# A change to a kernel

A Trainium2 kernel in raw Bass. Each change is traced through the code before it is run; then its result is given, and at the end why.

## The inputs

From the reference program:

~~~python
D_MODEL = 1024
BATCH = 1
SEQ = 2048
DEPTH = 1
SSM_WIDTH = D_MODEL // 2
SSM_GROUP = 16
SSM_GROUPS = SSM_WIDTH // SSM_GROUP
SSM_STATE = 64
SB_HEAD_DIM = 64
SB_WIDTH = D_MODEL // 2
SB_HEADS = SB_WIDTH // SB_HEAD_DIM
MIX_WIDTH = SSM_WIDTH + SB_WIDTH
IN_WIDTH = SSM_WIDTH + 3 * SB_WIDTH
Q_BLOCK = 128
MEM_LEN = 256
XA_HEADS = 4
XA_HEAD_DIM = 128
XA_WIDTH = XA_HEADS * XA_HEAD_DIM
D_FF = 4 * D_MODEL
NORM_EPS = 1e-6
DT_MIN = 1e-3
DT_MAX = 1e-1
kernel_name = "hymba_s5_stickbreaking_block"
_drawn_inputs = setup_inputs
def setup_inputs(seed: int = 0) -> dict:
    key = jax.random.key(seed)
    ks = jax.random.split(key, 32)
    def nrm(k, shape, scale):
        return jax.random.normal(k, shape, jnp.float32) * scale
    def gain(k, shape):
        return 1.0 + 0.01 * jax.random.normal(k, shape, jnp.float32)
    L = DEPTH
    n = jnp.arange(SSM_STATE, dtype=jnp.float32)
    return {
        "x": nrm(ks[0], (BATCH, SEQ, D_MODEL), 1.0),
        "mem": nrm(ks[1], (BATCH, MEM_LEN, D_MODEL), 1.0),
        "g_mix": gain(ks[2], (L, D_MODEL)),
        "w_in": nrm(ks[3], (L, D_MODEL, IN_WIDTH), D_MODEL ** -0.5),
        "ssm_a_re": -0.5 + 0.01 * jax.random.normal(ks[4], (L, SSM_GROUPS, SSM_STATE), jnp.float32),
        "ssm_a_im": jnp.pi * n + 0.01 * jax.random.normal(ks[5], (L, SSM_GROUPS, SSM_STATE), jnp.float32),
        "ssm_log_dt": jax.random.uniform(ks[6], (L, SSM_GROUPS), jnp.float32, math.log(DT_MIN), math.log(DT_MAX)),
        "ssm_b_re": nrm(ks[7], (L, SSM_GROUPS, SSM_STATE, SSM_GROUP), (2 * SSM_GROUP) ** -0.5),
        "ssm_b_im": nrm(ks[8], (L, SSM_GROUPS, SSM_STATE, SSM_GROUP), (2 * SSM_GROUP) ** -0.5),
        "ssm_c_re": nrm(ks[9], (L, SSM_GROUPS, SSM_GROUP, SSM_STATE), 0.5),
        "ssm_c_im": nrm(ks[10], (L, SSM_GROUPS, SSM_GROUP, SSM_STATE), 0.5),
        "ssm_d": nrm(ks[11], (L, SSM_WIDTH), 1.0),
        "ssm_w_glu": nrm(ks[12], (L, SSM_WIDTH, SSM_WIDTH), SSM_WIDTH ** -0.5),
        "sb_g_q": gain(ks[13], (L, SB_HEAD_DIM)),
        "sb_g_k": gain(ks[14], (L, SB_HEAD_DIM)),
        "g_out_ssm": gain(ks[15], (L, SSM_WIDTH)),
        "g_out_sb": gain(ks[16], (L, SB_WIDTH)),
        "w_out": nrm(ks[17], (L, MIX_WIDTH, D_MODEL), MIX_WIDTH ** -0.5),
        "g_xa": gain(ks[18], (L, D_MODEL)),
        "g_mem": gain(ks[19], (L, D_MODEL)),
        "xa_w_q": nrm(ks[20], (L, D_MODEL, XA_WIDTH), D_MODEL ** -0.5),
        "xa_w_kv": nrm(ks[21], (L, D_MODEL, 2 * XA_WIDTH), D_MODEL ** -0.5),
        "xa_g_q": gain(ks[22], (L, XA_HEAD_DIM)),
        "xa_g_k": gain(ks[23], (L, XA_HEAD_DIM)),
        "xa_w_o": nrm(ks[24], (L, XA_WIDTH, D_MODEL), XA_WIDTH ** -0.5),
        "g_mlp": gain(ks[25], (L, D_MODEL)),
        "w_up": nrm(ks[26], (L, D_MODEL, D_FF), D_MODEL ** -0.5),
        "w_down": nrm(ks[27], (L, D_FF, D_MODEL), D_FF ** -0.5),
    }
def setup_inputs(seed=0):
    import zlib
    import numpy as np
    out = dict(_drawn_inputs(seed))
    spreads = {}
    factors = {'g_mix': 6.438,
     'ssm_a_re': 8.0,
     'sb_g_q': 8.0,
     'sb_g_k': 8.0,
     'g_out_ssm': 8.0,
     'g_out_sb': 8.0,
     'g_xa': 8.0,
     'g_mem': 8.0,
     'xa_g_q': 8.0,
     'xa_g_k': 8.0,
     'g_mlp': 7.411}
    for name, (base, spread) in spreads.items():
        noise = np.random.default_rng([zlib.crc32(name.encode()), seed]).standard_normal(out[name].shape)
        drawn = base * np.exp(spread * noise) if base else spread * noise
        out[name] = __import__('jax').numpy.asarray(drawn.astype(out[name].dtype))
    for name, factor in factors.items():
        out[name] = (out[name] * factor).astype(out[name].dtype)
    return out
~~~

## The kernel

This version passes the check below. Parts that the changes do not touch are left out, as marked.

~~~python
import math
from contextlib import ExitStack, contextmanager
from concourse import mybir
F32 = mybir.dt.float32
F32R = mybir.dt.float32r
BF16 = mybir.dt.bfloat16
I32 = mybir.dt.int32
ALU = mybir.AluOpType
ACT = mybir.ActivationFunctionType
AX_X = mybir.AxisListType.X
P = 128
BANK = 512
D_MODEL = 1024
SEQ = 2048
SSM_WIDTH = 512
# ... lines 16 to 18 left out
HEADS = 8
HEAD = 64
SB_WIDTH = HEADS * HEAD
# ... lines 22 to 27 left out
KC = D_MODEL // P
SUB = P // SSM_GROUP
CHUNKS = SEQ // SUB
DMA = 16
class Tally:
    def __init__(self, sem, per, lead=2):
        self.sem, self.per, self.lead = sem, per, lead
    def start(self, eng):
        eng.sem_inc(self.sem, self.per * self.lead)
    def at(self, step, k):
        return step * self.per + (self.lead * self.per + k)
@contextmanager
def semaphores(nc, prefix):
    used = []
    def sem(name):
        used.append(nc.alloc_semaphore(name=prefix + name))
        return used[-1]
    yield sem
    nc.clear_and_free_semaphores(used)
    nc.all_engine_barrier()
class Chain:
    def __init__(self, eng, sem):
        self.eng, self.sem, self.base, self.n = eng, sem, 0, 0
    def begin(self, base):
        self.base, self.n = base, 0
# ... lines 53 to 89 left out
    def __init__(self, sem, small, spare, early, a_re, a_im, log_dt, b_re, b_im, c_re, c_im):
        G, PC, C = SSM_GROUPS, SSM_STATE, SSM_GROUP
        self.G, self.PC = G, PC
        self.a, self.log_dt, self.b, self.c = (a_re, a_im), log_dt, (b_re, b_im), (c_re, c_im)
        self.sem = sem
        self.params_in = sem("params_in")
        flat = spare[:, :, :].rearrange("p a f -> p (a f)")
        self.b_in = flat[:, 0:2 * G * C].rearrange("p (x g c) -> p x g c", x=2, c=C)
        self.c_rows = flat[:, 2 * G * C:2 * G * C + 12 * PC].rearrange("p (s x q) -> p s x q", s=4, x=3)
        self.a_rows = flat[0:G, 2 * G * C + 12 * PC:2 * G * C + 16 * PC].rearrange("p (x y q) -> p x y q", x=2, y=2)
        self.dt = small[:, 3 * P:3 * P + G]
        self.sgn = small[:, 3 * P + G:3 * P + G + 1]
        places = early[:, :, :].rearrange("p a f -> p (a f)")
        self.used = 0
        def home(*shape):
            size = math.prod(shape)
            place = places[:, self.used:self.used + size]
            self.used += size
            return place
        self.lam = home(2, G).rearrange("p (x g) -> p x g", g=G)
        self.num = home(16, G).rearrange("p (n g) -> p n g", g=G)
        self.abar = home(2, G).rearrange("p (x g) -> p x g", g=G)
        self.coef = home(2, G).rearrange("p (x g) -> p x g", g=G)
        self.pw = home(SUB + 1, 2, G).rearrange("p (n x g) -> p n x g", x=2, g=G)
        self.rho = home(G)
        self.turn8, self.turn64, self.turn128 = [home(2, G).rearrange("p (x g) -> p x g", g=G) for _ in range(3)]
        self.unit = home(4, G).rearrange("p (n g) -> p n g", g=G)
        later = home(2, G, C)
        self.cross = later[:, 0:2 * SUB * G].rearrange("p (n x g) -> p n x g", x=2, g=G)
        self.bb = later.rearrange("p (x g c) -> p x g c", x=2, c=C)
        self.swap = home(P)
        self.gm_raw = home(P)[0:KC, :]
# ... lines 122 to 162 left out
        G, pw, cross = self.G, self.pw, self.cross
# ... lines 164 to 178 left out
        for part, src in enumerate(self.a):
# ... lines 180 to 186 left out
        for part, src in enumerate((self.c[0], self.c[1], self.c[0])):
            sp.dma_start(self.c_rows[:, :, part, :], src.rearrange("(s g) c p -> (g c) s p", s=4)).then_inc(self.params_in, DMA)
def input_projection(nc, spare, early, scan, x, g_mix, w_in, g_q, g_k, u_dram, q_dram, k_dram, v_dram):
    ROWS = 256
    STEPS = SEQ // ROWS
    with ExitStack() as ctx:
        def sb(name, shape, dt=F32):
            return ctx.enter_context(nc.sbuf_tensor("p_" + name, shape, dt))
        def ps(name, shape):
            return ctx.enter_context(nc.psum_tensor("p_" + name, shape, F32))
        sem = ctx.enter_context(semaphores(nc, "p_"))
# ... lines 198 to 206 left out
        raw = sb("raw", [P, 2, 1024])
        w_raw = [raw[:, 0, :], raw[:, 1, :], spare[:, 0, :], spare[:, 1, :]]
        RAW = len(w_raw)
# ... lines 210 to 227 left out
        w_split = sem("w_split")
        x_loaded = [sem(f"x_loaded{j}") for j in range(2)]
        dve_chain = sem("dve_chain")
        w_hi_ready = sem("w_hi_ready")
# ... lines 232 to 321 left out
        def _(pool):
# ... lines 323 to 329 left out
            def body(c, b, more):
                for m in range(4):
                    pool.wait_ge(qk_normed.sem, qk_normed.at(c, m + 1))
                    view = qn[:, m % 2, :].rearrange("p (h d) -> p h d", h=HEADS)
                    gain = gq_row[:, m // 2, None, :].to_broadcast([P, HEADS, HEAD])
# ... lines 335 to 414 left out
        def _(dve):
# ... lines 416 to 442 left out
            def norm_qk(c, j):
# ... lines 444 to 448 left out
                for n in (2 * j, 2 * j + 1):
                    dve.wait_ge(qk_turned.sem, qk_turned.at(c - 1, n + 3) if n < 2 else qk_turned.at(c, n - 1))
                    scale = qstat[:, 2, (n % 2) * HEADS:(n % 2 + 1) * HEADS]
# ... lines 452 to 493 left out
        def _(pe):
# ... lines 495 to 517 left out
            def rows_product(c, b, n):
# ... lines 519 to 522 left out
                rows = slice(j * P, (j + 1) * P)
# ... lines 524 to 569 left out
def W_PIECE(n):
    part = (n // 4 + 1) % 4
# ... lines 572 to 583 left out
def stick_breaking(nc, q_dram, k_dram, v_dram, yt_dram, ahead):
    BLOCKS = SEQ // P
    HALF = SEQ // 2
    STEPS = HEADS // 2
# ... lines 588 to 590 left out
    SLOTS = [(s, a, *u) for s in range(STEPS) for u in UNITS for a in range(2)]
    N = len(SLOTS)
    PER_STEP = N // STEPS
    ZS, ONS, WS, WTS = 5, 6, 6, 8
    LEAD, TURN_LAG, ACT_LAG, DVE_LAG, GATHER_LAG, Y_LAG = 4, 3, 7, 5, 7, 9
    with ExitStack() as ctx:
# ... lines 597 to 605 stand in the diff
        never16 = sb("never16", [P, P], BF16)
        yt = sb("yt", [P, 4, BANK])
        on = [sb(f"on{b}", [P, WIDE]) for b in range(ONS)]
        left = [[sb(f"left{a}{b}", [P, SEQ + 1]) for b in range(2)] for a in range(2)]
        w = [sb(f"w{b}", [P, WIDE]) for b in range(WS)]
        wt = [sb(f"wt{b}", [P, WIDE // P, P]) for b in range(WTS)]
        one = sb("one", [P, 1])
        z_ps = [ctx.enter_context(nc.psum_tensor(f"a_ps_z{b}", [P, WIDE], F32)) for b in range(ZS)]
# ... lines 614 to 626 stand in the diff
        scanned = sem("scanned")
        weighed = sem("weighed")
        turned = sem("turned")
# ... lines 630 to 633 left out
        groups = [(m, t0, min(4, (s[4] - s[3]) // P - t0)) for m, s in enumerate(SLOTS)
                  for t0 in range(0, (s[4] - s[3]) // P, 4)]
        first_group = [next(i for i, g in enumerate(groups) if g[0] == m) for m in range(N)] + [len(groups)]
        by_act = [g % 3 != 2 for g in range(len(groups))]
# ... lines 638 to 643 stand in the diff
                eng.wait_ge(of, count)
        def wait_gathered(eng, slots):
            wait(eng, pairs_gathered, (slots + 1) // 2)
# ... lines 647 to 649 left out
        def load_begin(eng, a, cols, done_q, done_k):
            eng.dma_start(q2[a][:, cols].bitcast(F32), q_dram[a, :, cols]).then_inc(done_q, DMA)
            for dst, part in ((k2_hi[a][0], 0), (k2_lo[a][0], 1)):
                for copy in range(2):
                    eng.dma_start(dst[copy * HEAD:(copy + 1) * HEAD, cols].bitcast(F32),
                                  k_dram[a, part * HEAD:(part + 1) * HEAD, cols]).then_inc(done_k, DMA)
        @block.sync
        def _(sp):
            def load_half(s, half):
                cols = slice(half * HALF, (half + 1) * HALF)
                r = (2 * s + half) % 3
                if s > 0:
                    scores_of_q = final_slot[(s - 1) * BLOCKS + (BLOCKS // 2 - 1 if half == 0 else BLOCKS - 1)] + 1
                    wait(sp, scored, scores_of_q)
                for a in range(2):
                    sp.dma_start(q2[a][:, cols].bitcast(F32), q_dram[2 * s + a, :, cols]).then_inc(q_loaded[half], DMA)
                step_out = s - 1 if half else s - 2
                wait(sp, scored, (step_out + 1) * PER_STEP)
                for a in range(2):
                    for dst, part in ((k2_hi[a][r], 0), (k2_lo[a][r], 1)):
                        for copy in range(2):
                            sp.dma_start(dst[copy * HEAD:(copy + 1) * HEAD, :].bitcast(F32),
                                         k_dram[2 * s + a, part * HEAD:(part + 1) * HEAD, cols]).then_inc(k_loaded[half], DMA)
# ... lines 673 to 677 left out
            def store_half(s, half):
                for part in (2 * half, 2 * half + 1):
                    wait(sp, y_copied, (s * BLOCKS + (part + 1) * 4) // 2)
                    sp.dma_start(yt_dram[s * P:(s + 1) * P, part * BANK:(part + 1) * BANK], yt[:, part, :]
                                 ).then_inc(y_stored[part], DMA)
# ... lines 683 to 687 left out
            for a in range(2):
                load_begin(sp, a, slice(BANK, HALF), q_loaded[0], k_loaded[0])
            load_half(0, 1)
            ahead.load_first(sp, ahead_loaded)
            for s in range(STEPS):
                store_half(s, 0)
                if s + 1 < STEPS:
                    load_half(s + 1, 0)
# ... lines 696 to 706 stand in the diff
            pool.wait_ge(constants, 2)
            pool.tensor_copy(ident16[:, :], ident[:, :]).then_inc(constants, 1)
            pool.memset(never16[:, :], 0.0).then_inc(constants, 1)
            pool.wait_ge(constants, 4)
            pool.affine_select(out=never16[:, :], in_=never16[:, :], compare_op=ALU.is_gt, fill=-1e30, base=0,
                               pattern=[[-1, P]], channel_multiplier=1).then_inc(constants, 1)
            for m, (s, a, i, k0, k1, first, last) in enumerate(SLOTS):
                at = SEQ - (i + 1) * P
# ... lines 715 to 721 left out
        def _(act):
            load_begin(act, 1, slice(0, BANK), begin_loaded[1], begin_loaded[1])
            def sigmoids(m):
                s, a, i, k0, k1, first, last = SLOTS[m]
                z = z_ps[m % ZS][:, 0:k1 - k0]
                act.wait_ge(scored, m + 1)
                if m >= ONS:
                    act.wait_ge(weighed, m - ONS + 1)
                act.activation(on[m % ONS][:, 0:k1 - k0], z, ACT.Sigmoid, scale=SCALE).then_inc(sig_on, 1)
                act.activation(z, z, ACT.Sigmoid, scale=-SCALE).then_inc(sig_off, 1)
            def copies(m):
                for g in range(first_group[m], first_group[m + 1]):
                    if by_act[g]:
                        _, t0, n = groups[g]
                        act.wait_ge(turned, g + 1)
# ... lines 737 to 747 stand in the diff
                for b in range(2):
                    dve.memset(left[a][b][:, SEQ:SEQ + 1], 1.0).then_inc(ones_ready, 1)
            dve.memset(one[:, :], 1.0).then_inc(ones_ready, 1)
            dve.wait_ge(ones_ready, 5)
            def scan(m):
                s, a, i, k0, k1, first, last = SLOTS[m]
                at = SEQ - (i + 1) * P
# ... lines 755 to 772 left out
            def copy_y(m):
                s, a, i, k0, k1, first, last = SLOTS[m]
                if last and a == 1 and i % 2:
                    part = i // 4
                    two = slice((i % 4 - 1) * P, (i % 4 + 1) * P)
# ... lines 778 to 783 stand in the diff
                if DVE_LAG <= m < N + DVE_LAG:
# ... lines 785 to 790 stand in the diff
            def score(m):
                s, a, i, k0, k1, first, last = SLOTS[m]
                if s == 0 and i == 0:
# ... lines 794 to 814 left out
                mm.then_inc(scored, 1)
# ... lines 816 to 851 left out
def ssm_scan(nc, small, scan, u_dram, y_dram, mem, g_mem, w_kv, g_q, g_k, kt_dram, mv_dram):
# ... lines 853 to 856 left out
    LO = 64
# ... lines 858 to 860 left out
    with ExitStack() as ctx:
        def sb(name, shape, dt=F32):
            return ctx.enter_context(nc.sbuf_tensor("s_" + name, shape, dt))
        def ps(name, shape):
            return ctx.enter_context(nc.psum_tensor("s_ps_" + name, shape, F32))
        sem = scan.sem
# ... lines 867 to 886 left out
        part = [sb(f"part{level}", [P, 2, 2, 2, LO << level]) for level in range(2)]
# ... lines 888 to 959 left out
        y_stored = [sem(f"y_stored{i}") for i in range(2)]
# ... lines 961 to 1045 left out
        def _(act):
# ... lines 1047 to 1057 left out
            for j in range(MT):
                act.wait_ge(mem_turned, j + 1)
                for k in range(KC):
                    act.activation(memt[:, k, j * P:(j + 1) * P], turned_mem[j][k // 4][:, k % 4 * P:(k % 4 + 1) * P], ACT.Copy,
                                   scale=gm_col[:, k:k + 1]).then_inc(mem_copied, 1)
# ... lines 1063 to 1104 left out
            for i in range(MT * H):
                act.activation(kn[:, i, :], key_ps[i // H][:, i % H * XA_HEAD:(i % H + 1) * XA_HEAD], ACT.Copy,
                               scale=kstat[:, 2, i:i + 1]).then_inc(keys_normed, 1)
# ... lines 1108 to 1111 left out
            for i in range(2):
                act.activation(kt[:, 2 * i:2 * i + 2, :], turned_keys[i][:, :].rearrange("p (h m) -> p h m", h=2), ACT.Copy,
                               scale=gains[:, 2:3]).then_inc(kv_copied, 1)
# ... lines 1115 to 1362 left out
class MixInputs:
    ROWS = 512
    TILES = ROWS // P
    NF = SSM_WIDTH // P
# ... lines 1367 to 1374 stand in the diff
        self.w_raw = h_raw[:, :self.RAW, :]
        self.xt = h_raw[:, self.RAW:self.RAW + self.TILES, :]
        self.ys = self.xt[:, self.FIRST_ROWS:, :].rearrange("p b (o r) -> p (b o) r", o=2)
# ... lines 1378 to 1383 stand in the diff
        src, dst = ((self.u_dram, self.u), (self.y_ssm_dram, self.y))[which]
        for f in range(self.NF):
            sp.dma_start(dst[:, f, :].rearrange("p (l n) -> p l n", l=SUB),
                         src[f * P:(f + 1) * P, :, c * self.NCH:(c + 1) * self.NCH]).then_inc(done, DMA)
    def load_x(self, sp, c, j, done):
        row = c * self.ROWS + j * P
        sp.dma_start(self.xt[:, j, :], self.x[row:row + P, :]).then_inc(done, DMA)
    def load_weights(self, sp, n, done):
        m = n - self.W_SB
# ... lines 1393 to 1397 left out
        sp.dma_start(self.raw(n), src).then_inc(done, DMA)
    def load_first(self, sp, done):
# ... lines 1400 to 1404 left out
        for n in range(self.RAW):
            self.load_weights(sp, n, done)
        for j in range(self.FIRST_ROWS):
            self.load_x(sp, 0, j, done)
# ... lines 1409 to 1415 stand in the diff
    AHEAD = 3
    def __init__(self, sem, small, h_raw, hv_u, x1_dram, w_q):
        self.sem, self.x1_dram, self.w_q = sem, x1_dram, w_q
        self.ident = small[:, P:2 * P]
        self.first_stat = small[:, 3 * P + 64:3 * P + 68]
        self.hv_u = hv_u
        self.ident_ready = sem("ident_ready")
        self.g_loaded = sem("g_loaded")
        self.w_hi_ready = sem("w_hi_ready")
        self.w_split = sem("w_split")
        self.first_normed = sem("first_normed")
        self.w_raw = h_raw[:, :self.RAW, :]
        self.xt = h_raw[:, self.RAW:self.RAW + self.TILES, :]
        self.w_loaded = [sem(f"w_loaded{i}") for i in range(self.RAW)]
        self.x_loaded = [sem(f"x_loaded{i}") for i in range(self.TILES)]
        self.x1_stored = sem("x1_stored")
    def raw(self, n):
        return self.w_raw[:, n % self.RAW, :].rearrange("p (o f) -> p o f", o=2)
    def place(self, hv_rest, g_row):
        self.g_row = g_row
        four = "p a (b q) -> p (a b) q"
        self.glu_hi, self.glu_lo, self.ys_hi = (hv_rest[:, 2 * i:2 * i + 2, :].rearrange(four, b=2) for i in range(3))
        self.wq_parts = self.hv_u[:, :, :].rearrange(four, b=2), self.ys_hi
        self.wq_lo = hv_rest[:, 0:4, :].rearrange(four, b=2)
    def wq_hi(self, k, count):
        return self.wq_parts[k // 4][:, k % 4:k % 4 + count, :]
    def load_weights(self, sp, n):
        src = self.w_q[2 * n * P:(2 * n + 2) * P, :].rearrange("(o p) f -> p o f", p=P)
        sp.dma_start(self.raw(n), src).then_inc(self.w_loaded[n], DMA)
    def load_x(self, sp, t):
        sp.dma_start(self.xt[:, t % self.TILES, :], self.x1_dram[t * P:(t + 1) * P, :]
                     ).then_inc(self.x_loaded[t % self.TILES], DMA)
def mix_heads(nc, first, yt_dram, x1_dram, cross, g_xa):
    ROWS, TILES, NF, RAW = first.ROWS, first.TILES, first.NF, first.RAW
    W_SB, W_GLU = first.W_SB, first.W_GLU
    STEPS = SEQ // ROWS
    PRODUCTS = 2 * TILES
    with ExitStack() as ctx:
        def sb(name, shape, dt=F32):
            return ctx.enter_context(nc.sbuf_tensor("m_" + name, shape, dt))
        def ps(name, shape):
            return ctx.enter_context(nc.psum_tensor("m_ps_" + name, shape, F32))
# ... lines 1458 to 1465 stand in the diff
        gate = cross.g_row[:, :].rearrange("p (b r) -> p b r", b=2)
        y2 = sb("y2", [P, NF, ROWS])
        y2_sq = sb("y2_sq", [P, NF, ROWS])
        y2_hi = sb("y2_hi", [P, NF, ROWS], F32R)
        y2_lo = sb("y2_lo", [P, NF, ROWS], F32R)
# ... lines 1471 to 1478 stand in the diff
        mix_ps = [ps(f"mix{i}", [P, D_MODEL]) for i in range(2)]
        glu_ps = [ps(f"glu{i}", [P, BANK]) for i in range(2)]
        sum_ps = ps("sum", [P, BANK])
# ... lines 1482 to 1489 stand in the diff
        ys_loaded = sem("ys_loaded")
        skipped = Tally(sem("skipped"), NF)
# ... lines 1492 to 1502 left out
        ys_squared = Tally(sem("ys_squared"), NF)
        y2_folded = Tally(sem("y2_folded"), 2)
# ... lines 1505 to 1512 stand in the diff
        ACT_TALLIES = [gelued, g_high, gated, y2_squared, y2_high, ys_squared, ys_high]
        DVE_TALLIES = [skipped, y2_ready, y2_low, y2_normed, ys_normed, ys_low, added]
        PE_TALLIES = [glued, y2_summed, ys_summed, made]
# ... lines 1516 to 1529 stand in the diff
                tally.start(sp)
            sp.sem_inc(uy_loaded, 2 * NF * DMA)
            for done in w_loaded + x_loaded[:first.FIRST_ROWS] + [ys_loaded]:
# ... lines 1533 to 1537 left out
            def load_ys(c):
                if c == 1:
                    sp.wait_ge(w_split, W_PIECES)
                else:
                    sp.wait_ge(ys_squared.sem, ys_squared.at(c - 1, NF))
                    sp.wait_ge(ys_high.sem, ys_high.at(c - 1, NF))
                    sp.wait_ge(ys_low.sem, ys_low.at(c - 1, NF))
                sp.dma_start(ys[:, :, :], yt_dram[:, c * ROWS:(c + 1) * ROWS].rearrange("(f p) r -> p f r", p=P)
                             ).then_inc(ys_loaded, DMA)
            def load_x(c, j):
# ... lines 1548 to 1553 stand in the diff
            sp.wait_ge(ys_high.sem, ys_high.at(0, NF))
            sp.wait_ge(ys_low.sem, ys_low.at(0, NF))
            for j in range(first.FIRST_ROWS, TILES):
                first.load_x(sp, 0, j, x_loaded[j])
            for c in range(STEPS):
                more = c + 1 < STEPS
                if more:
                    load_uy(c + 1)
                    load_ys(c + 1)
                else:
                    sp.wait_ge(ys_high.sem, ys_high.at(c, NF))
                    sp.wait_ge(ys_low.sem, ys_low.at(c, NF))
# ... lines 1566 to 1615 left out
        def _(act):
            for tally in ACT_TALLIES:
                tally.start(act)
            def gelus(c):
# ... lines 1620 to 1624 left out
                for f in range(NF):
                    act.wait_ge(gelued.sem, gelued.at(c, f + 1))
                    act.wait_ge(glued.sem, glued.at(c - 1, NF))
                    act.activation(g_hi[:, f, :], g[:, f, :], ACT.Copy).then_inc(g_high.sem, 1)
            def gated_high(c, f):
# ... lines 1630 to 1634 left out
                act.activation(y2_hi[:, f, :], y2[:, f, :], ACT.Copy).then_inc(y2_high.sem, 1)
# ... lines 1636 to 1642 left out
            def highs_ys(c, src, count):
                act.wait_ge(ys_loaded, count)
                act.wait_ge(made.sem, made.at(c - 1, TILES))
                for f in range(NF):
                    act.activation(ys_hi[:, f, :], src[:, f, :], ACT.Copy).then_inc(ys_high.sem, 1)
            def split(n):
                act.wait_ge(w_loaded[n % RAW], (n // RAW + 1) * DMA)
                hi, lo, k = w_piece(n)
                if k is None:
                    act.activation(hi, raw(n), ACT.Copy).then_inc(w_hi_ready, 1)
# ... lines 1653 to 1661 stand in the diff
            gelus(0)
            for n in range(W_SB + W_GLU, W_PIECES):
                split(n)
            act.wait_ge(w_split, W_PIECES)
            def body(c, more):
                for f in range(NF):
                    gated_high(c, f)
                if more:
                    highs_ys(c + 1, ys, c * DMA + 2 * DMA)
# ... lines 1671 to 1675 left out
            for n in range(cross.RAW):
                act.wait_ge(cross.w_loaded[n], DMA)
                if 2 * n == KC // 2:
                    act.wait_ge(made.sem, made.at(STEPS - 1, TILES))
                act.activation(cross.wq_hi(2 * n, 2), cross.raw(n), ACT.Copy).then_inc(cross.w_hi_ready, 1)
            act.wait_ge(cross.x_loaded[0], DMA)
            act.wait_ge(y2_summed.sem, y2_summed.at(STEPS - 1, 1))
# ... lines 1683 to 1685 left out
        def _(dve):
# ... lines 1687 to 1694 left out
            def glu_low(c, f):
# ... lines 1696 to 1699 left out
                dve.wait_ge(ys_low.sem, ys_low.at(c, NF))
# ... lines 1701 to 1716 left out
            def split(n):
                dve.wait_ge(w_hi_ready, n + 1)
                hi, lo, k = w_piece(n)
                if k is None:
                    dve.tensor_tensor(lo, raw(n), hi.bitcast(F32), ALU.subtract).then_inc(w_split, 1)
                else:
                    dve.scalar_tensor_tensor(lo, raw(n), gain[:, k:k + 1], hi.bitcast(F32), ALU.mult, ALU.subtract
                                             ).then_inc(w_split, 1)
            def lows_ys(c, src, some=range(NF)):
                for f in some:
                    dve.wait_ge(ys_high.sem, ys_high.at(c, f + 1))
                    dve.wait_ge(made.sem, made.at(c - 1, TILES))
                    dve.tensor_tensor(ys_lo[:, f, :], src[:, f, :], ys_hi[:, f, :].bitcast(F32), ALU.subtract
                                      ).then_inc(ys_low.sem, 1)
            def add(c, i, count=None):
# ... lines 1732 to 1736 left out
                    dve.wait_ge(x_loaded[j], count)
                else:
                    dve.wait_ge(added.sem, added.at(c, j + 1))
# ... lines 1740 to 1748 stand in the diff
            for f in range(NF):
                dve.wait_ge(g_high.sem, g_high.at(0, f + 1))
                dve.tensor_tensor(g_lo[:, f, :], g[:, f, :], g_hi[:, f, :].bitcast(F32), ALU.subtract).then_inc(g_low.sem, 1)
            for n in range(W_SB + W_GLU, W_PIECES):
                split(n)
            def weights_low(pieces):
                dve.wait_ge(glued.sem, glued.at(STEPS - 1, NF))
                for n in pieces:
                    dve.wait_ge(cross.w_hi_ready, n + 1)
                    place = slice(2 * n, 2 * n + 2)
                    dve.tensor_tensor(cross.wq_lo[:, place, :], cross.raw(n), cross.wq_hi(2 * n, 2).bitcast(F32),
                                      ALU.subtract).then_inc(cross.w_split, 1)
# ... lines 1761 to 1794 left out
        def _(pe):
# ... lines 1796 to 1798 left out
            def three_passes(out, hi_a, lo_a, hi_b, lo_b, start, stop):
                pe.matmul(out, hi_a, hi_b, start=start, stop=False)
                pe.matmul(out, hi_a, lo_b, start=False, stop=False)
                return pe.matmul(out, lo_a, hi_b, start=False, stop=stop)
            def glu(c, f):
                pe.wait_ge(w_split, W_SB + W_GLU)
# ... lines 1805 to 1819 left out
            def product(c, i, hi, lo, rows, by_k=False):
                pe.wait_ge(added.sem, added.at(c, i - 1) if i >= 2 else added.at(c - 1, PRODUCTS - 1 + i))
                base = NF - i // TILES * NF
                for o in range(2):
                    cols = slice(o * BANK, (o + 1) * BANK)
                    for k in range(NF):
# ... lines 1826 to 1833 stand in the diff
            def body(c, ys_squares, by_k=False):
                if not by_k:
                    pe.wait_ge(ys_low.sem, ys_low.at(c, NF))
                product(c, 0, ys_hi, ys_lo, rows(0), by_k)
                product(c, 1, ys_hi, ys_lo, rows(1))
# ... lines 1839 to 1845 left out
                pe.wait_ge(w_split, W_PIECES)
# ... lines 1847 to 1854 left out
class UpInputs:
    ROWS = 1024
    FB = 256
    SLOTS = 4
    READY = 8
    ONE, TWO, SIX, SEVEN, FOUR, FIVE, THREE = range(7)
    def __init__(self, nc, ctx, small, h_raw, hv_first, w_raw, x2_dram, x2_sums, g_mlp, w_up):
        def sb(name, shape, dt=F32):
            return ctx.enter_context(nc.sbuf_tensor("h_" + name, shape, dt))
        KH = KC // 2
        self.nc = nc
        self.sem = ctx.enter_context(semaphores(nc, "f_"))
        self.last_stored = self.sem("last_stored")
        self.x2_dram, self.x2_sums, self.g_mlp, self.w_up = x2_dram, x2_sums, g_mlp, w_up
        self.h_raw = h_raw
        self.xr = sb("xr", [P, 4, 1024])
        self.w_raw = w_raw
        self.w_sum = sb("w_sum", [P, 3, KH, P])
        self.wv_all = sb("wv", [P, 7, 1024], F32R)
        self.hv_first = hv_first
        self.ident = small[:, P:2 * P]
        self.g_col = small[:, 32:32 + KC]
        self.stat = small[:, 64:128].rearrange("p (i n) -> p i n", n=SEQ // P)
        self.raw = self.w_raw[:, :, :].rearrange("p a (b f) -> p (a b) f", f=self.FB)
        self.A11, self.A12 = self.raw[:, :KH, :P], self.raw[:, KH:, :P]
        self.A21, self.A22 = self.raw[:, :KH, P:], self.raw[:, KH:, P:]
        self.S1, self.S2, self.S3 = (self.w_sum[:, i, :, :] for i in range(3))
        self.S4 = self.S2
        self.H11, self.H12 = self.h_raw[:, :KH, :BANK], self.h_raw[:, :KH, BANK:]
        self.H21, self.H22 = self.h_raw[:, KH:, :BANK], self.h_raw[:, KH:, BANK:]
        self.W_SRC = {self.ONE: self.A11, self.SIX: self.S2, self.TWO: self.A12, self.SEVEN: self.S3,
                      self.FIVE: self.S1, self.FOUR: self.A22, self.THREE: self.S4}
        self.W_SUMS = {self.FIVE: 1, self.SIX: 2, self.SEVEN: 3, self.THREE: 4}
# ... lines 1888 to 1910 left out
        cols = slice(n % 8 * P, (n % 8 + 1) * P)
        return dve.tensor_tensor(self.h_raw[:, :, cols], src, self.g_col[:, :, None].to_broadcast([P, KC, P]), ALU.mult)
def cross_attention(nc, cross, x1_dram, kt_dram, mv_dram, w_q, w_o, x2_dram, x2_sums, up):
    TILES = cross.TILES
    STEPS = SEQ // (P * TILES)
# ... lines 1916 to 1918 left out
    RAW = cross.RAW
    TRAIL = 2
    with ExitStack() as ctx:
        def sb(name, shape, dt=F32):
            return ctx.enter_context(nc.sbuf_tensor("x_" + name, shape, dt))
        def ps(name, shape):
            return ctx.enter_context(nc.psum_tensor("x_ps_" + name, shape, F32))
        sem = cross.sem
# ... lines 1927 to 1955 left out
        w_hi_ready, w_split = cross.w_hi_ready, cross.w_split
# ... lines 1957 to 1980 left out
        h_turned, q_made, q_turned, scored, p_turned, o_made, x_made = [
# ... lines 1982 to 1994 left out
        raw = cross.raw
        def pipeline(eng, stage, lags, before, link=None, ahead={}):
# ... lines 1997 to 2095 left out
        def _(act):
            for t in (x_squared, h_high, q_squared, o_high, exped, pt_ready, x2_squared):
                t.start(act)
            def split(n):
                act.wait_ge(w_loaded[n % RAW], (n // RAW + 1) * DMA)
                src, hi, lo = w_piece(n)
                act.activation(hi, raw(n), ACT.Copy).then_inc(w_hi_ready, 1)
# ... lines 2103 to 2194 left out
        def _(dve):
# ... lines 2196 to 2198 left out
            def split(n):
                dve.wait_ge(w_hi_ready, n + 1)
                src, hi, lo = w_piece(n)
                dve.tensor_tensor(lo, raw(n), hi.bitcast(F32), ALU.subtract).then_inc(w_split, 1)
# ... lines 2203 to 2305 left out
        def _(pe):
            for t in (h_turned, q_made, q_turned, scored, p_turned, o_made, x_made):
                t.start(pe)
            def three_passes(out, hi_a, lo_a, hi_b, lo_b, start, stop):
                pe.matmul(out, hi_a, hi_b, start=start, stop=False)
                pe.matmul(out, hi_a, lo_b, start=False, stop=False)
                return pe.matmul(out, lo_a, hi_b, start=False, stop=stop)
# ... lines 2313 to 2398 left out
def mlp(nc, up, x2_dram, w_down, a_dram, out):
    ROWS = up.ROWS
# ... lines 2401 to 2414 left out
    PRODUCTS = 7
    with ExitStack() as ctx:
        def sb(name, shape, dt=F32):
            return ctx.enter_context(nc.sbuf_tensor("f_" + name, shape, dt))
        def ps(name, shape):
            return ctx.enter_context(nc.psum_tensor("f_ps_" + name, shape, F32))
        sem = up.sem
        big = sb("big", [P, 20, 1024], F32R)
        u2 = sb("u2", [P, BANK])
        h_raw, w_raw, xr, ident, stat, wv = up.h_raw, up.w_raw, up.xr, up.ident, up.stat, up.wv
# ... lines 2425 to 2464 left out
        w_high = Tally(sem("w_high"), PRODUCTS)
# ... lines 2466 to 2499 left out
        for c, first in enumerate(BOUNDS[1:], 1):
# ... lines 2501 to 2505 left out
        def _(sp):
# ... lines 2507 to 2512 left out
            def store_a(b, chunk, which, i, ff, half):
                sp.wait_ge(squared.sem, squared.at(b, which))
                f = (b - chunk * BLOCKS) * FB + ff * P
                rows = chunk * ROWS + half * BANK
# ... lines 2517 to 2531 left out
            def copy_x2(n):
                rows = slice(n * P, (n + 1) * P)
# ... lines 2534 to 2702 left out
        def _(dve):
# ... lines 2704 to 2782 left out
            def body(b, plain=False, down=False):
# ... lines 2784 to 2839 left out
                if not plain and b == TURN_TO:
                    dve.wait_ge(h_copied, 2 * TILES)
                    dve.tensor_tensor(T3, H22, H12, ALU.subtract).then_inc(h_summed[1], 1)
            program(dve, body)
        @block.tensor
        def _(pe):
# ... lines 2846 to 2852 left out
            def product(b, i, plain):
                pe.wait_ge(w_low.sem, w_low.at(b, i + 1))
                if not plain and b in BOUNDS:
                    pe.wait_ge(hv_low, LOWS[BOUNDS.index(b)][i])
# ... lines 2857 to 2880 left out
def decoder_block(nc, t, out):
# ... lines 2882 to 2887 left out
    y_ssm = scratch("y_ssm", SSM_WIDTH, SUB, CHUNKS)
    y_sb = scratch("y_sb", SB_WIDTH, SEQ)
    x1 = scratch("x1", SEQ, D_MODEL)
    x2 = scratch("x2", SEQ, D_MODEL)
    x2_sums = scratch("x2_sums", P, SEQ // P)
    a = scratch("a", D_FF, SEQ)
    kt = scratch("kt", P, XA_HEADS, MEM)
    mv = scratch("mv", P, MEM // P, XA_WIDTH)
    with nc.sbuf_tensor("small", [P, 480], F32) as small:
        with nc.sbuf_tensor("spare", [P, 2, 1024], F32) as spare, nc.sbuf_tensor("early", [P, 3, 1024], F32) as early, \
                semaphores(nc, "s_") as sem:
            scan = ScanInputs(sem, small, spare, early, t["ssm_a_re"], t["ssm_a_im"], t["ssm_log_dt"], t["ssm_b_re"], t["ssm_b_im"],
                              t["ssm_c_re"], t["ssm_c_im"])
# ... lines 2901 to 2915 stand in the diff
                row_ctx.close()
                cross_ctx.close()
                mlp(nc, up, x2, t["w_down"], a, out)
INPUTS = ("x", "mem", "g_mix", "w_in", "ssm_a_re", "ssm_a_im", "ssm_log_dt", "ssm_b_re", "ssm_b_im", "ssm_c_re",
          "ssm_c_im", "ssm_d", "ssm_w_glu", "sb_g_q", "sb_g_k", "g_out_ssm", "g_out_sb", "w_out", "g_xa", "g_mem",
          "xa_w_q", "xa_w_kv", "xa_g_q", "xa_g_k", "xa_w_o", "g_mlp", "w_up", "w_down")
# ... lines 2922 to 2935 left out
~~~

## The check

Each version is built for the chip and then run in the instruction-level simulator with its race detector on. The run must end, and the outputs must be finite and agree with the reference within bounds. A version can fail by a data race, a semaphore race, a deadlock, NaN or inf, wrong values, a read of memory that it has not written, or a refusal by the build. The simulator fills memory that was never written with NaN and refuses most reads of bytes that still belong to an earlier tile.

## Change 1, to the kernel above

~~~diff
--- before.py
+++ after.py
@@ -597,9 +597,7 @@
         def sb(name, shape, dt=F32):
             return ctx.enter_context(nc.sbuf_tensor("a_" + name, shape, dt))
         sem = ctx.enter_context(semaphores(nc, "a_"))
-        q2 = [sb(f"q2_{a}", [P, SEQ], F32R) for a in range(2)]
-        k2_hi = [[sb(f"k2_hi{a}{r}", [P, HALF], F32R) for r in range(3)] for a in range(2)]
-        k2_lo = [[sb(f"k2_lo{a}{r}", [P, HALF], F32R) for r in range(3)] for a in range(2)]
+        q2, k2_hi, k2_lo = ahead.q2, ahead.k2_hi, ahead.k2_lo
         v = [[sb(f"v{a}{r}", [P, BLOCKS * HEAD // 2]) for r in range(3)] for a in range(2)]
         ident = sb("ident", [P, P])
         ident16 = sb("ident16", [P, P], BF16)
@@ -614,13 +612,14 @@
         wt_ps = [ctx.enter_context(nc.psum_tensor(f"a_ps_wt{b}", [P, BANK], F32)) for b in range(2)]
         y_ps = ctx.enter_context(nc.psum_tensor("a_ps_y", [P, BANK], F32))
         ahead_loaded = sem("ahead_loaded")
+        ahead_ys = sem("ahead_ys")
         constants = sem("constants")
         ones_ready = sem("ones_ready")
         q_loaded = [sem(f"q_loaded{h}") for h in range(2)]
         k_loaded = [sem(f"k_loaded{h}") for h in range(2)]
         v_loaded = [sem(f"v_loaded{h}") for h in range(2)]
         begin_loaded = [sem(f"begin_loaded{a}") for a in range(2)]
-        y_stored = [sem(f"y_stored{part}") for part in range(4)]
+        y_stored = ahead.y_stored
         scored = sem("scored")
         sig_on = sem("sig_on")
         sig_off = sem("sig_off")
@@ -638,6 +637,8 @@
         acts_before = [sum(by_act[:g]) for g in range(len(groups) + 1)]
         blocks_of = [s * BLOCKS + i for s, a, i, *_ in SLOTS]
         final_slot = [max(m for m in range(N) if blocks_of[m] == n) for n in range(STEPS * BLOCKS)]
+        YS_AT, YS_LAG = [N - 20 + 4 * f for f in range(ahead.NF)], 2
+        HIGH_AT, LOW_AT = [N, N + 2, N + 4], [N + 5, N + 6, N + 7]
         block = ctx.enter_context(nc.Block())
         def wait(eng, of, count):
             if count > 0:
@@ -696,11 +697,10 @@
                     load_half(s + 1, 1)
                 else:
                     sp.wait_ge(y_stored[0], STEPS * DMA)
-                    ahead.load_ys(sp, yt_dram, ahead_loaded)
+                    ahead.load_ys(sp, yt_dram, ahead_ys)
                 store_half(s, 1)
             sp.wait_ge(ahead_loaded, ahead.FIRST_LOADS * DMA)
-            for part in range(4):
-                sp.wait_ge(y_stored[part], STEPS * DMA)
+            sp.wait_ge(ahead_ys, DMA)
         @block.gpsimd
         def _(pool):
             fill_identity(pool, ident[:, :], constants)
@@ -737,11 +737,24 @@
                         wait_gathered(act, m - WTS + 1)
                         act.activation(wt[m % WTS][:, t0:t0 + n, :], wt_ps[g % 2][:, 0:n * P].rearrange("p (t q) -> p t q", q=P),
                                        ACT.Copy).then_inc(copied_a, 1)
+            def ys_high(f):
+                act.wait_ge(ahead_ys, DMA)
+                act.activation(ahead.ys_hi[:, f, :], ahead.ys[:, f, :], ACT.Copy).then_inc(ahead.ys_high, 1)
+            def weights_high(n):
+                act.wait_ge(ahead_loaded, ahead.FIRST_LOADS * DMA)
+                act.wait_ge(scored, N)
+                act.activation(ahead.w_part(0, n), ahead.raw(n), ACT.Copy, scale=ahead.gain_of(n)).then_inc(ahead.w_high, 1)
             for m in range(N + ACT_LAG):
                 if m < N:
                     sigmoids(m)
                 if m >= ACT_LAG:
                     copies(m - ACT_LAG)
+                if m in YS_AT:
+                    ys_high(YS_AT.index(m))
+                if m in HIGH_AT:
+                    weights_high(HIGH_AT.index(m))
+            for n in range(len(HIGH_AT), ahead.W_SB):
+                weights_high(n)
         @block.vector
         def _(dve):
             for a in range(2):
@@ -778,6 +791,14 @@
                     wait_gathered(dve, m + 1)
                     wait(dve, y_stored[part], s * DMA)
                     dve.tensor_copy(yt[:, part, two], y_ps[:, 0:2 * P]).then_inc(y_copied, 1)
+            def ys_low(f):
+                dve.wait_ge(ahead.ys_high, f + 1)
+                dve.tensor_tensor(ahead.ys_lo[:, f, :], ahead.ys[:, f, :], ahead.ys_hi[:, f, :].bitcast(F32), ALU.subtract
+                                  ).then_inc(ahead.ys_low, 1)
+            def weights_low(n):
+                dve.wait_ge(ahead.w_high, n + 1)
+                dve.scalar_tensor_tensor(ahead.w_part(1, n), ahead.raw(n), ahead.gain_of(n), ahead.w_part(0, n).bitcast(F32),
+                                         ALU.mult, ALU.subtract).then_inc(ahead.w_split, 1)
             for m in range(N + Y_LAG):
                 if m >= Y_LAG:
                     copy_y(m - Y_LAG)
@@ -785,6 +806,12 @@
                     copies(m - DVE_LAG)
                 if m < N:
                     scan(m)
+                if m - YS_LAG in YS_AT:
+                    ys_low(YS_AT.index(m - YS_LAG))
+                if m in LOW_AT:
+                    weights_low(LOW_AT.index(m))
+            for n in range(len(LOW_AT), ahead.W_SB):
+                weights_low(n)
         @block.tensor
         def _(pe):
             pe.wait_ge(constants, 5)
@@ -1367,8 +1394,11 @@
     NCH = ROWS // SUB
     RAW = 4
     W_SB, W_GLU = 4, 2
-    def __init__(self, nc, small, h_raw, hv_u, y, x, u_dram, y_ssm_dram, d_skip, w_glu, g_ssm, g_sb, w_out):
+    def __init__(self, nc, sem, small, h_raw, hv_u, y, x, u_dram, y_ssm_dram, d_skip, w_glu, g_ssm, g_sb, w_out):
         self.nc = nc
+        self.y_stored = [sem(f"y_stored{part}") for part in range(SEQ // self.ROWS)]
+        self.w_high, self.w_split = sem("out_high"), sem("out_split")
+        self.ys_high, self.ys_low = sem("ys_high"), sem("ys_low")
         self.x, self.u_dram, self.y_ssm_dram, self.w_glu, self.w_out = x, u_dram, y_ssm_dram, w_glu, w_out
         self.u = hv_u[:, :, :].bitcast(F32).rearrange("p a (b r) -> p (a b) r", b=2)
         self.y = y[:, :, :].rearrange("p a (b r) -> p (a b) r", b=2)
@@ -1378,6 +1408,17 @@
         self.gain = small[:, 0:KC]
         self.skip = small[:, KC:KC + self.NF]
         self.vectors = ((g_ssm, self.gain[:, 0:self.NF]), (g_sb, self.gain[:, self.NF:KC]), (d_skip, self.skip[:, :]))
+    def place(self, hv_rest, out_sb, ys_lo):
+        self.q2 = [hv_rest[:, 2 * a:2 * a + 2, :].rearrange("p b f -> p (b f)") for a in range(2)]
+        self.k2_hi, self.k2_lo = ([[late[:, a, :] if r == 1 else out_sb[:, 4 * (r // 2) + 2 * part + a, :] for r in range(3)]
+                                   for a in range(2)] for part, late in enumerate((hv_rest[:, 4:6, :], ys_lo)))
+        four = "p a (b q) -> p (a b) q"
+        self.ys_hi, self.ys_lo = hv_rest[:, 4:6, :].rearrange(four, b=2), ys_lo[:, :, :].rearrange(four, b=2)
+        self.out_sb = out_sb
+    def w_part(self, part, n):
+        return self.out_sb[:, 2 * n + part, :].rearrange("p (o f) -> p o f", o=2)
+    def gain_of(self, n):
+        return self.gain[:, self.NF + n:self.NF + n + 1]
     def raw(self, n):
         return self.w_raw[:, n % self.RAW, :].rearrange("p (o f) -> p o f", o=2)
     def load_uy(self, sp, c, which, done):
@@ -1409,7 +1450,7 @@
     def load_ys(self, sp, yt_dram, done):
         sp.dma_start(self.ys[:, :, :], yt_dram[:, 0:self.ROWS].rearrange("(f p) r -> p f r", p=P)).then_inc(done, DMA)
     FIRST_ROWS = 2
-    FIRST_LOADS = 2 * NF + 3 + RAW + FIRST_ROWS + 1
+    FIRST_LOADS = 2 * NF + 3 + RAW + FIRST_ROWS
 class CrossInputs:
     RAW = 4
     TILES = 4
@@ -1458,8 +1499,7 @@
         sem = ctx.enter_context(semaphores(nc, "m_"))
         u, y, xt, gain, skip, raw = first.u, first.y, first.xt, first.gain, first.skip, first.raw
         glu_hi, glu_lo = cross.glu_hi, cross.glu_lo
-        out_hi = sb("out_hi", [P, KC, D_MODEL], F32R)
-        out_lo = sb("out_lo", [P, KC, D_MODEL], F32R)
+        out_ssm = sb("out_ssm", [P, 2 * NF, D_MODEL], F32R)
         g = sb("g", [P, NF, ROWS])
         g_hi = sb("g_hi", [P, NF, ROWS], F32R)
         g_lo = sb("g_lo", [P, NF, ROWS], F32R)
@@ -1471,8 +1511,7 @@
         ys_sq = first.w_raw[:, 0:2, :].rearrange("p b (o r) -> p (b o) r", o=2)
         ys = first.w_raw[:, 2:4, :].rearrange("p b (o r) -> p (b o) r", o=2)
         ys_first, ys_sq_first = first.ys, y2_sq
-        ys_hi = cross.ys_hi
-        ys_lo = sb("ys_lo", [P, NF, ROWS], F32R)
+        ys_hi, ys_lo = first.ys_hi, first.ys_lo
         ones = sb("ones", [P, 1])
         norm = sb("norm", [P, 2, TILES])
         stat = sb("stat", [P, 4, 2, TILES])
@@ -1482,8 +1521,7 @@
         consts = sem("consts")
         first_squared = sem("first_squared")
         w_loaded = [sem(f"w_loaded{i}") for i in range(RAW)]
-        w_hi_ready = sem("w_hi_ready")
-        w_split = sem("w_split")
+        w_hi_ready, w_split = first.w_high, first.w_split
         dve_link = sem("dve_link")
         uy_loaded = sem("uy_loaded")
         x_loaded = [sem(f"x_loaded{j}") for j in range(TILES)]
@@ -1505,8 +1543,8 @@
         ys_folded = Tally(sem("ys_folded"), 2)
         y2_normed = Tally(sem("y2_normed"), 1)
         ys_normed = Tally(sem("ys_normed"), 1)
-        ys_high = Tally(sem("ys_high"), NF)
-        ys_low = Tally(sem("ys_low"), NF)
+        ys_high = Tally(first.ys_high, NF)
+        ys_low = Tally(first.ys_low, NF)
         made = Tally(sem("made"), PRODUCTS)
         added = Tally(sem("added"), PRODUCTS)
         stored = [Tally(sem(f"stored{j}"), DMA) for j in range(TILES)]
@@ -1516,14 +1554,15 @@
         block = ctx.enter_context(nc.Block())
         POOL_TALLIES = [g_low, y2_folded, ys_folded]
         W_PIECES = W_GLU + KC
+        def out(part, k, cols):
+            return (out_ssm if k < NF else first.out_sb)[:, k % NF * 2 + part, cols]
         def w_piece(n):
             m = n - W_SB
             if 0 <= m < W_GLU:
                 rows = slice(2 * m, 2 * m + 2)
                 return glu_hi[:, rows, :], glu_lo[:, rows, :], None
             k = NF + n if m < 0 else m - W_GLU
-            return (out_hi[:, k, :].rearrange("p (o f) -> p o f", o=2),
-                    out_lo[:, k, :].rearrange("p (o f) -> p o f", o=2), k)
+            return *(out(part, k, slice(0, D_MODEL)).rearrange("p (o f) -> p o f", o=2) for part in range(2)), k
         @block.sync
         def _(sp):
             for tally in stored:
@@ -1548,6 +1587,9 @@
                 sp.wait_ge(stored[j].sem, stored[j].at(c - 1, DMA))
                 first.load_x(sp, c, j, x_loaded[j])
             for n in range(RAW, W_PIECES):
+                if n == W_SB + W_GLU:
+                    for part in range(STEPS):
+                        sp.wait_ge(first.y_stored[part], SB_WIDTH // P * DMA)
                 sp.wait_ge(w_split, n - RAW + 1)
                 first.load_weights(sp, n, w_loaded[n % RAW])
             sp.wait_ge(ys_squared.sem, ys_squared.at(0, NF))
@@ -1653,9 +1695,6 @@
                 else:
                     act.activation(hi, raw(n), ACT.Copy, scale=gain[:, k:k + 1]).then_inc(w_hi_ready, 1)
             act.wait_ge(ys_loaded, DMA)
-            for n in range(W_SB):
-                split(n)
-                act.activation(ys_hi[:, n, :], ys_first[:, n, :], ACT.Copy).then_inc(ys_high.sem, 1)
             for n in range(W_SB, W_SB + W_GLU):
                 split(n)
             squares_ys(0, ys_first, ys_sq_first)
@@ -1740,9 +1779,6 @@
                 dve.wait_ge(made.sem, made.at(c, i + 1))
                 dve.scalar_tensor_tensor(xt[:, j, :], mix_ps[i % 2][:, :], norm[:, half, j:j + 1], xt[:, j, :],
                                          ALU.mult, ALU.add).then_inc(added.sem, 1)
-            for n in range(W_SB):
-                split(n)
-                lows_ys(0, ys_first, [n])
             skips(0, 8 * DMA)
             for n in range(W_SB, W_SB + W_GLU):
                 split(n)
@@ -1826,8 +1862,8 @@
                         if by_k and o == 0:
                             pe.wait_ge(w_split, k + 1)
                             pe.wait_ge(ys_low.sem, ys_low.at(c, k + 1))
-                        mm = three_passes(mix_ps[i % 2][:, cols], hi[:, k, rows], lo[:, k, rows], out_hi[:, base + k, cols],
-                                          out_lo[:, base + k, cols], k == 0, k == NF - 1)
+                        mm = three_passes(mix_ps[i % 2][:, cols], hi[:, k, rows], lo[:, k, rows], out(0, base + k, cols),
+                                          out(1, base + k, cols), k == 0, k == NF - 1)
                 mm.then_inc(made.sem, 1)
             def rows(j):
                 return slice(j * P, (j + 1) * P)
@@ -2901,15 +2937,21 @@
             input_projection(nc, spare, early, scan, t["x"], t["g_mix"], t["w_in"], t["sb_g_q"], t["sb_g_k"], u, q, k, v)
             ssm_scan(nc, small, scan, u, y_ssm, t["mem"], t["g_mem"], t["xa_w_kv"], t["xa_g_q"], t["xa_g_k"], kt, mv)
         with nc.sbuf_tensor("h_raw", [P, KC, 1024], F32) as h_raw, nc.sbuf_tensor("hv_u", [P, 2, 1024], F32R) as hv_u, \
-                nc.sbuf_tensor("w_raw", [P, 2, 1024], F32) as w_raw, ExitStack() as cross_ctx:
-            cross = CrossInputs(cross_ctx.enter_context(semaphores(nc, "x_")), small, h_raw, hv_u, x1, t["xa_w_q"])
-            first = MixInputs(nc, small, h_raw, hv_u, w_raw, t["x"], u, y_ssm, t["ssm_d"], t["ssm_w_glu"], t["g_out_ssm"],
+                nc.sbuf_tensor("w_raw", [P, 2, 1024], F32) as w_raw, nc.sbuf_tensor("hv_rest", [P, 6, 1024], F32R) as hv_rest, \
+                ExitStack() as cross_ctx, ExitStack() as out_ctx:
+            out_sb = out_ctx.enter_context(nc.sbuf_tensor("out_sb", [P, 8, 1024], F32R))
+            ys_lo = out_ctx.enter_context(nc.sbuf_tensor("ys_lo", [P, 2, 1024], F32R))
+            sem = cross_ctx.enter_context(semaphores(nc, "x_"))
+            cross = CrossInputs(sem, small, h_raw, hv_u, x1, t["xa_w_q"])
+            first = MixInputs(nc, sem, small, h_raw, hv_u, w_raw, t["x"], u, y_ssm, t["ssm_d"], t["ssm_w_glu"], t["g_out_ssm"],
                               t["g_out_sb"], t["w_out"])
+            first.place(hv_rest, out_sb, ys_lo)
             stick_breaking(nc, q, k, v, y_sb, first)
-            with nc.sbuf_tensor("hv_rest", [P, 6, 1024], F32R) as hv_rest, ExitStack() as ctx, ExitStack() as row_ctx:
+            with ExitStack() as ctx, ExitStack() as row_ctx:
                 g_row = row_ctx.enter_context(nc.sbuf_tensor("g_row", [P, D_MODEL], F32, side="right"))
                 cross.place(hv_rest, g_row)
                 mix_heads(nc, first, y_sb, x1, cross, t["g_xa"])
+                out_ctx.close()
                 hv_first = [hv_u[:, :, :]] + [hv_rest[:, i:i + 2, :] for i in (4, 0, 2)]
                 up = UpInputs(nc, ctx, small, h_raw, hv_first, w_raw, x2, x2_sums, t["g_mlp"], t["w_up"])
                 cross_attention(nc, cross, x1, kt, mv, t["xa_w_q"], t["xa_w_o"], x2, x2_sums, up)
~~~

### Trace

1. The hunks in order.
 - stick_breaking head: `q2`, `k2_hi`, `k2_lo` come from `ahead`; new semaphore `ahead_ys`; `y_stored` moves to `ahead`; `YS_AT`, `HIGH_AT`, `LOW_AT` are added.
 - sync: `load_ys` counts on `ahead_ys`; the final wait on four `y_stored` becomes one on `ahead_ys`.
 - ACT: `ys_high(f)` and `weights_high(n)` are added. DVE: `ys_low(f)` and `weights_low(n)`.
 - MixInputs: five kinds of semaphore, `place`, `w_part`, `gain_of`; `FIRST_LOADS` loses 1.
 - mix_heads: `out_hi`/`out_lo` become `out_ssm` plus `out_sb`; `ys_hi`/`ys_lo` and four semaphores are taken over; the first four splits on ACT and DVE go; a wait on `y_stored` is added before the load at n == 6; PE operands go through `out`.
 - decoder_block: `hv_rest`, `out_sb`, `ys_lo` are allocated before stick_breaking; `out_ctx.close()` follows mix_heads.

2. Counts of first loads. `FIRST_LOADS = 2 * NF + 3 + RAW + FIRST_ROWS` = 8 + 3 + 4 + 2 = 17. The former extra 1 was ys, now on `ahead_ys`. It consistently counts one DMA of 16, which `sp.wait_ge(ahead_ys, DMA)` meets.

3. Does mix_heads see coherent counts? `w_high` and `w_split` reach 4 each in stick_breaking. DVE `split(4)` waits `w_hi_ready` ≥ 5, so the first glu piece by ACT gives 5. The sync loop at n = 4 waits `w_split` ≥ 1, already true. `ys_high` holds 4; `tally.start` adds 2 * 4, giving 12 = `at(0, NF)`. `ys_low` is the same. These close.

4. Are the y stores ordered before later loads from DRAM? Parts 2 and 3 of the last step may still be in flight when stick_breaking ends. Before n = 6 the sync engine waits `first.y_stored[part]` ≥ `SB_WIDTH // P * DMA` = 64 for each of four parts, and `load_ys(1)` stands after that loop on the same queue. `y_stored` lives under the `x_` prefix, so the `a_` clear does not touch it. Does the SBUF source `yt` stay safe once stick_breaking frees it? The old loop waited for all four stores; now only part 0's semaphore is waited for in full, before `load_ys`, and parts 2 and 3 are stored after it. The tensor allocated next in that space might be written while parts 2 and 3 are still read. The addresses are not worked out here, so this stays a possible, secondary point.

5. Layout of `place`. `q2[a]` = `hv_rest[:, 2a:2a+2]`, rows 0 to 3. For r = 0, `out_sb` rows are 0 + 2 * part + a = 0..3; for r = 2, rows 4..7. For r = 1, `k2_hi[a][1]` = `hv_rest[:, 4 + a]` and `k2_lo[a][1]` = `ys_lo[:, a]`. `ys_hi` is `hv_rest[:, 4:6]` split into four pieces of 512, and `ys_lo` likewise. So `ys_hi[:, 0]` is `k2_hi[0][1][:, 0:512]`, f = 1 its columns 512:1024, and f = 2, 3 the same for a = 1. The ys parts alias exactly ring slot 1.

6. Which keys are in slot 1 during the last step? `r = (2 * s + half) % 3`: s = 0 gives 0, 1; s = 1 gives 2, 0; s = 2 gives 1, 2; s = 3 gives 0, 1. So at s = 3 slot 0 holds keys 0..1023, slot 1 holds keys 1024..2047, and slot 2 is the one no longer needed. Slot 1 is live until the last query block has been scored against the upper keys.

7. When is slot 1 overwritten? The five z tensors, two wt and one y occupy the eight PSUM banks, so WIDE is at most 512. Block 15 has 2048 keys, at least 4 units, with two heads at least 8 slots. The `UNITS` lines are left out; `left[a][b][:, SEQ:SEQ + 1] = 1.0` with `at = SEQ - (i + 1) * P` shows a suffix scan that starts at the diagonal, and `store_half`'s counts need ascending blocks. With four units a block, block 14 is slots N-16..N-9 and block 15 N-8..N-1; upper keys of block 15 are read at N-8..N-5. `YS_AT` is N-20, N-16, N-12, N-8.

8. Is `ys_high` held back by any wait on those scores? Its only own wait is `act.wait_ge(ahead_ys, DMA)`. In ACT's program it follows `sigmoids(m)`, which waits `scored` ≥ m + 1, so at f = 0 only N-19 slots need be scored. `weights_high` has `act.wait_ge(scored, N)`; `ys_high` lacks any such wait. `ahead_ys` comes from `load_ys`, behind `y_stored[0]` reaching 64, which proves only that early blocks of step 3 are done. So `ys_hi` overwrites half of head 0's upper keys before blocks 14 and 15 are scored with them.

9. Could PE be far enough ahead to have finished? z has `ZS` = 5 slots, so PE can hold at most about five slots beyond the oldest unreleased z. From ACT's N-20 it cannot have scored N-8..N-5. The first of those keys to be written, head 0's 1024..1535, are replaced by y data on any schedule under this order.

10. Is it a race as well, or an ordered overwrite? `ys_low(f)` on DVE is issued at slots N-18, N-14, N-10, N-6, waits `ahead.ys_high` ≥ f + 1, and writes `ys_lo`, that is `k2_lo[.][1]`. PE's score of slot m needs z[m % 5], hence at latest the users of slot m - 5. For f = 2, DVE writes `ys_lo[:, 2]` = `k2_lo[1][1][:, 0:512]` after `scan(N-10)`. Slot N-5 is head 1, keys 1024..1535 of block 15, and may run as soon as z of slot N-10 is released. Its read and DVE's write, issued right after `scan(N-10)`, have no semaphore between them: DVE never waits `scored` for N-5, and PE never waits `ys_low` here on a printed line. f = 0 at N-18 meets slot N-14 (head 0, block 14, keys 1024..1535) in the same way: that slot needs only slot N-19's z. The PE waits at lines 794 to 814 are left out, but stick_breaking has no reason to wait on the new `ys_low`, and its diff hunks add none. The architecture page of the Trainium skill states that engines are ordered only through semaphores, and that unsynced concurrent access to the same memory is a real hazard.

11. The remaining places. `weights_high(n)` writes `out_sb` rows after `scored` ≥ N, so slots 0 and 2 are free. `weights_low` follows `w_high`. `gain` is loaded with the `vectors`, inside the 17 loads ACT waits for, and DVE follows ACT. ACT and DVE operands are SBUF float32 with F32R outputs, the same forms as the removed splits. `w_piece` for k = 4..7 addresses `out_sb` rows 2(k - 4) + part, matching `w_part`. `out_ctx` closes after mix_heads, its last user. These close.

12. Weighing. Slot 1 of the key ring is live at s = 3, while `ys_high` and `ys_low` write it from slot N-20 on with no wait on `scored`. This gives unordered write/read pairs between DVE (or ACT) and PE, and wrong scores in heads 6 and 7 besides. The race detector meets the unordered pairs during the run, before the outputs are compared, so a data race is forecast first; wrong values come second, should the detector find every pair ordered. The `yt` stores left in flight are a lesser third.

Verdict before the run: it fails with a data race (chance of passing: 6 in 100).

### Result

The version failed with a data race.

~~~text
RaceCondition: Single-core race (core 0)
WRITE(ys_lo) without proper synchronization with prior op READ(ys_lo) which is PE instruction #5289, but this WRITE is only synchronized with PE instructions through #5287.
Prior Instruction I-14021 :  PE Matmult out=[dt.float32@a_ps_z4_set:[[512, 128], [1, 512]]] in=[dt.float32r@ys_lo_set+384:[[2048, 128], [1, 512]], dt.float32r@hv_rest_set+1792:[[6144, 128], [1, 128]]] start_tensor_calc=False stop_tensor_calc=False tile_size=(128, 128) tile_position=(0, 0) 
Current Instruction I-9547 : DVE TensorTensor wait:S[x_ys_high]>=1 out=[dt.float32r@ys_lo_set:[[2048, 128], [1, 512]]] in=[dt.float32@h_raw_set+6144:[[8192, 128], [1, 512]], dt.float32@hv_rest_set+4096:[[6144, 128], [1, 512]]] op=AluOpType.subtract  update:S[x_ys_low]++1
~~~

## Trying a fix

Step 10 found it: DVE's f = 0 write to `ys_lo`, waiting `x_ys_high` >= 1, is ordered only through PE #5287. PE #5289 reads offsets 1792 and 384: head 0, block 14, keys 1408 to 1919. Starting `YS_AT` at N orders both writers after every score.

~~~diff
--- before.py
+++ after.py
@@ -638,5 +638,5 @@
         blocks_of = [s * BLOCKS + i for s, a, i, *_ in SLOTS]
         final_slot = [max(m for m in range(N) if blocks_of[m] == n) for n in range(STEPS * BLOCKS)]
-        YS_AT, YS_LAG = [N - 20 + 4 * f for f in range(ahead.NF)], 2
+        YS_AT, YS_LAG = [N + f for f in range(ahead.NF)], 2
         HIGH_AT, LOW_AT = [N, N + 2, N + 4], [N + 5, N + 6, N + 7]
         block = ctx.enter_context(nc.Block())
~~~

ACT reaches N only after `sigmoids(N - 1)` waited `scored` >= N, so `ys_high` follows every key read; `ys_low` inherits that through `ahead.ys_high`. The indices N to N+3 and N+2 to N+5 lie inside both loops, so all four increments remain. ACT's copies do not wait on `ys_low`, so no wait cycle is expected. Left-out waits and the `yt` stores, which the wait before n = 6 likely covers, remain the risk. Chance of passing: 85 in 100.

The patched version passed the check.

The pass confirms that with `YS_AT` from N to N+3 the ys splits end unordered use of slot 1; the patched version was not run on a chip. It is a cure, not a quieter check. It gives up the overlap of these splits with the last 20 score slots; they still run before `stick_breaking` ends. "likely covers" for the `yt` stores was a guess, with the addresses not worked out: the wait before n = 6 holds back the sync engine's loads from there on and the splits that wait for them, not what other engines write earlier in `mix_heads`.

## Why change 1 failed

Whoever writes a key slot ahead of time must be ordered after the last PE score that reads it. In `place`, `late[:, a, :] if r == 1` lays `ys_hi` and `ys_lo` over a slot that step 3 still reads. Before the change the keys had tensors of their own, and the ys split ran in `mix_heads`, after `stick_breaking`.

A chip would be harmed: the Trainium skill's architecture page calls unsynchronized access to one memory a real hazard, and later block 15 scores would read y data (not run).

The trace in hindsight. The forecast of a data race was right. Step 10 decided it, after steps 5 to 7 had found slot 1 live: it named `ys_low` at f = 0 against a block 14 score of head 0. Its unit is false: "keys 1024..1535" for block 14. The reported read shows that the units do not start at the slot's edge; it covers the 512 keys that end with block 14's own 128 (1792 to 1919), so the units likely count down from the diagonal, and the reported score is then slot N-16 by step 7's count, not N-14. The unit lines were left out, so the step's choice was a guess.

Step 8's "before blocks 14 and 15 are scored" is said of `ys_hi` and is unproven for block 14: the reported read, of the low part, came before DVE's write to `ys_lo`, and the report gives no order for the high part. Step 9 rests on unprinted z-reuse waits. The `yt` doubt of step 4 did not show in the run of the patched version, which leaves those stores as they were.

To carry over. When a buffer is laid over one slot of a rotating ring, compute which slots the last step still uses, and check that each early writer is ordered, directly or through other waits, after the last reader of the bytes it writes.
